# A change to a kernel

A Trainium2 kernel in raw Bass. Each change is traced through the code before it is run; then its result is given, and at the end why.

## The inputs

From the reference program:

~~~python
D_MODEL = 1024
BATCH = 1
SEQ = 256
DEPTH = 2
N_MIXERS = 4
RMS_EPS = 1e-6
LN_EPS = 1e-5
MLA_HEADS = 16
MLA_Q_RANK = 384
MLA_KV_RANK = 256
MLA_NOPE = 64
MLA_ROPE = 32
MLA_V = 64
ROPE_BASE = 10000.0
Q_BLOCK = 128
LRU_WIDTH = D_MODEL
LRU_HEADS = 8
LRU_HEAD_DIM = LRU_WIDTH // LRU_HEADS
CONV_WIDTH = 4
LRU_C = 8.0
POOL_WINDOWS = (2, 4, 8, 16)
POOL_GROUP = D_MODEL // len(POOL_WINDOWS)
GMLP_WIDTH = D_MODEL
GMLP_GROUPS = 4
GMLP_GROUP_DIM = GMLP_WIDTH // GMLP_GROUPS
GMLP_CHUNK = 128
D_FF = 3584
N_EXPERTS = 8
TOP_K = 2
MOE_BLOCK = 256
kernel_name = "hybrid_interleaved_mla_rglru_pool_gmlp_moe"
~~~

The reference program's inputs, by name, type and shape:

~~~text
x: float32 [1, 256, 1024]
positions: int32 [1, 256]
norm_mix: float32 [2, 1024]
norm_ffn: float32 [2, 1024]
norm_final: float32 [1024]
mla_w_in: float32 [1, 1024, 672]
mla_q_norm: float32 [1, 384]
mla_kv_norm: float32 [1, 256]
mla_w_uq: float32 [1, 384, 1536]
mla_w_ukv: float32 [1, 256, 2048]
mla_w_o: float32 [1, 1024, 1024]
lru_w_in: float32 [1, 1024, 2048]
lru_conv_w: float32 [1, 4, 1024]
lru_conv_b: float32 [1, 1024]
lru_w_a: float32 [1, 8, 128, 128]
lru_b_a: float32 [1, 1024]
lru_w_x: float32 [1, 8, 128, 128]
lru_b_x: float32 [1, 1024]
lru_lam: float32 [1, 1024]
lru_w_out: float32 [1, 1024, 1024]
pool_w_grp: float32 [0, 4, 256, 256]
pool_scale: float32 [0, 1024]
gmlp_w_in: float32 [0, 1024, 2048]
gmlp_ln_g: float32 [0, 1024]
gmlp_ln_b: float32 [0, 1024]
gmlp_w_s: float32 [0, 4, 128, 128]
gmlp_b_s: float32 [0, 4, 128]
gmlp_w_out: float32 [0, 1024, 1024]
ffn_w_gate: float32 [1, 1024, 3584]
ffn_w_up: float32 [1, 1024, 3584]
ffn_w_down: float32 [1, 3584, 1024]
moe_w_router: float32 [1, 1024, 8]
moe_w_gate: float32 [1, 8, 1024, 3584]
moe_w_up: float32 [1, 8, 1024, 3584]
moe_w_down: float32 [1, 8, 3584, 1024]
~~~

## The kernel

This version passes the check below. Parts that the changes do not touch are left out, as marked.

~~~python
from contextlib import ExitStack
import numpy as np
import concourse.bass as bass
from concourse import mybir
F32 = mybir.dt.float32
F32R = mybir.dt.float32r
BF16 = mybir.dt.bfloat16
I32 = mybir.dt.int32
ALU = mybir.AluOpType
ACT = mybir.ActivationFunctionType
AX = mybir.AxisListType.X
P = 128
BANK = 512
# ... lines 14 to 16 left out
def trunk(nc, x, positions, norm_mix, norm_ffn, norm_final, mla_w_in, mla_q_norm, mla_kv_norm,
# ... lines 18 to 20 left out
    T, D = x.shape[1], x.shape[2]
    TT, KT = T // P, D // P
# ... lines 23 to 26 left out
    HEADS, V = 16, 64
    NOPE = V
    QK = NOPE + ROPE
    SCALE = float(QK) ** -0.5
    F = ffn_w_gate.shape[2]
    E = moe_w_router.shape[2]
    STEPS = F // BANK
    BLOCKS = 3
    SLOT_TOKENS = 32 * BLOCKS
    SLOTS = 6
    RING = 14
    UNIT = 2048
    CONV = lru_conv_w.shape[1]
    assert T == 256 and D == 1024 and F % BANK == 0 and LAT == 672
    with ExitStack() as ctx:
        def sb(stack, name, shape, dt):
            return stack.enter_context(nc.sbuf_tensor(name, shape, dt))
        def sem(name):
            return ctx.enter_context(nc.semaphore(name))
        raw = sb(ctx, "raw", [P, SLOTS, UNIT], F32)
# ... lines 47 to 49 left out
        par = sb(ctx, "par", [P, 64], F32)
# ... lines 51 to 58 left out
        psum = ctx.enter_context(nc.psum_tensor("psum", [P, 8, BANK], F32))
        with ExitStack() as split:
# ... lines 61 to 70 left out
            with ExitStack() as s:
                gain_ffn = sb(s, "gain_ffn", [P, D], F32)
                xn_ffn = sb(s, "xn_ffn", [P, TT, D], F32)
                xTh_ffn = sb(s, "xTh_ffn", [P, KT, T], F32R)
                xTl_ffn = sb(s, "xTl_ffn", [P, KT, T], F32R)
                hid_f = sb(s, "hid_f", [P, TT, BANK], F32)
                hTh_f = sb(s, "hTh_f", [P, TT, 4, P], F32R)
                hTl_f = sb(s, "hTl_f", [P, TT, 4, P], F32R)
            with ExitStack() as s:
                gain_lru = sb(s, "gain_lru", [P, 2 * D], F32)
                xn_lru = sb(s, "xn_lru", [P, TT, D], F32)
                xTh_lru = sb(s, "xTh_lru", [P, KT, T], F32R)
# ... lines 83 to 91 stand in the diff
            xn_moe = sb(s, "xn_moe", [P, TT, D], F32)
            gain_moe = sb(s, "gain_moe", [P, D], F32)
            gain_out = sb(s, "gain_out", [P, D], F32)
            with ExitStack() as s2:
                xT_moe = sb(s2, "xT_moe", [P, KT, T], F32)
            with ExitStack() as s2:
                xn_out = sb(s2, "xn_out", [P, TT, D], F32)
            y_main = sb(s, "y_main", [SLOT_TOKENS, D], F32)
            y_sum = sb(s, "y_sum", [SLOT_TOKENS, D], F32)
            xg = sb(s, "xg", [P, KT, SLOT_TOKENS], F32)
            hT = sb(s, "hT", [P, 3, 4, SLOT_TOKENS], F32)
            hid = sb(s, "hid", [SLOT_TOKENS, BANK], F32)
            onehot = sb(s, "onehot", [P, TT, SLOT_TOKENS], F32)
            onehot_T = sb(s, "onehot_T", [SLOT_TOKENS, T], F32)
            before = sb(s, "before", [P, P], F32)
# ... lines 107 to 131 left out
        decay = gain_lru.rearrange("p (c t) -> p c t", t=T)
        drive = x_br[:, :, CONV - 1:]
        CB, BA, LAM = 32, 40, 56
        states = xn_lru.rearrange("p a (c t) -> p (a c) t", t=T)
        landed = [sem(f"landed{n}") for n in range(SLOTS)]
        hi_done = [sem(f"hi_done{n}") for n in range(SLOTS)]
        lo_done = [sem(f"lo_done{n}") for n in range(SLOTS)]
        used = [sem(f"used{n}") for n in range(SLOTS)]
# ... lines 140 to 145 stand in the diff
            return n % SLOTS, LRU_BASE + n // SLOTS + 1
        x_in = [sem(f"x_in{t}") for t in range(TT)]
        x_again = sem("x_again")
        gain_lat = sem("gain_lat")
        wx_landed = sem("wx_landed")
# ... lines 151 to 153 left out
        mult_in = sem("mult_in")
        mult_ready = sem("mult_ready")
# ... lines 156 to 203 left out
        pads = sem("pads")
# ... lines 205 to 207 left out
        xbr_copied = sem("xbr_copied")
        gate_ps = sem("gate_ps")
        gate_copied = sem("gate_copied")
        xc_ready = sem("xc_ready")
        xc_hi = sem("xc_hi")
# ... lines 213 to 225 stand in the diff
        xT_moe_v = sem("xT_moe_v")
        logit_ps = sem("logit_ps")
        top_diff = sem("top_diff")
        top_exp = sem("top_exp")
        mask_ready = sem("mask_ready")
        rank_ps = sem("rank_ps")
        plan_ready = sem("plan_ready")
        m_landed = landed + [sem(f"m_landed{n}") for n in range(SLOTS, RING)]
        m_used = used + [sem(f"m_used{n}") for n in range(SLOTS, RING)]
# ... lines 235 to 262 left out
        L_X, L_AX, L_G, L_OUT = 0, 4, 5, 9
# ... lines 264 to 273 left out
        def unit(t, s, b):
            return t[:, s, 0:UNIT // b * b].rearrange("p (a b) -> p a b", b=b)
        def load(sp, use, src):
            s, n = use
            if not isinstance(n, int) or n > 1:
                sp.wait_ge(lo_done[s], n - 1)
            a, b = src.shape[1], src.shape[2]
            dst = raw[:, s, 0:a * b].rearrange("p (a b) -> p a b", b=b)
            sp.dma_start(dst, src).then_inc(landed[s], 16)
        def split_hi(act, use, width=UNIT):
            s, n = use
            act.wait_ge(landed[s], n * 16)
            if not isinstance(n, int) or n > 1:
                act.wait_ge(used[s], n - 1)
            act.activation(w_hi[:, s, 0:width], raw[:, s, 0:width], ACT.Copy).then_inc(hi_done[s], 1)
        def split_lo(eng, use, width=UNIT):
            s, n = use
            eng.wait_ge(hi_done[s], n)
            eng.tensor_tensor(w_lo[:, s, 0:width], raw[:, s, 0:width], w_hi[:, s, 0:width].bitcast(F32),
                              ALU.subtract).then_inc(lo_done[s], 1)
# ... lines 294 to 296 left out
        def product(pe, out_ap, terms, start=True, stop=True, marks=(), units=()):
            marks, units = dict(marks), dict(units)
            for n, (sh, sl, mh, ml) in enumerate(terms):
                if n in units:
                    ready(pe, units[n])
                first, last = start and n == 0, stop and n == len(terms) - 1
                lone = dict(skip_group_check=True) if not (start and stop) else {}
                pe.matmul(out_ap, sh, mh, start=first, stop=False, **lone)
                pe.matmul(out_ap, sh, ml, start=False, stop=False, **lone)
                mm = pe.matmul(out_ap, sl, mh, start=False, stop=last, **lone)
                if n in marks:
                    mm.then_inc(marks[n], 1)
        def transpose_tokens(pe, phase, src):
            for t in range(TT):
                pe.wait_ge(xn_ready, TT * phase + t + 1)
                for h in range(2):
                    for a in range(4):
                        kt = 4 * h + a
                        mm = pe.transpose(psum[:, 2 * t + h, a * P:(a + 1) * P],
                                          src[:, t, kt * P:(kt + 1) * P], ident[:])
                    mm.then_inc(xT_ps, 1)
        def xT_high(act, phase, dst):
            for t in range(TT):
                for h in range(2):
                    act.wait_ge(xT_ps, 4 * phase + 2 * t + h + 1)
                    act.activation(dst[:, 4 * h:4 * h + 4, t * P:(t + 1) * P],
                                   psum[:, 2 * t + h].rearrange("p (a b) -> p a b", b=P),
                                   ACT.Copy).then_inc(xT_hi, 1)
        def xT_low(dve, phase, dst, high):
            for t in range(TT):
                for h in range(2):
                    dve.wait_ge(xT_hi, 4 * phase + 2 * t + h + 1)
                    area = (slice(None), slice(4 * h, 4 * h + 4), slice(t * P, (t + 1) * P))
                    dve.tensor_tensor(dst[area], psum[:, 2 * t + h].rearrange("p (a b) -> p a b", b=P),
                                      high[area].bitcast(F32), ALU.subtract).then_inc(xT_lo, 1)
# ... lines 332 to 346 left out
        def done(eng, n, j, u):
            s, lap = place(j, u)
            eng.wait_ge(m_used[s], laps(s, n, lap + 1))
        BANK_G, BANK_U, BANK_Y, BANK_T = 0, 1, (2, 3), (4, 5)
        MAIN_BANKS = [6, 7, 2, 3, 0, 1]
        QUARTERS = [slice(32 * n, 32 * (n + 1)) for n in range(4)]
        SLOT_ROWS = slice(0, SLOT_TOKENS)
        ITEMS = [(b, d) for d in range(2) for b in range(BLOCKS)]
        H_BUF = [0, 1, 0, 1, 0, 1, 2]
# ... lines 356 to 358 left out
        def _(sp):
            for t in range(TT):
                sp.dma_start(res[:, t, :], x[0, t * P:(t + 1) * P, :]).then_inc(x_in[t], 16)
# ... lines 362 to 365 left out
            sp.wait_ge(heads_over, 1)
            sp.dma_start(res[:], x[0].rearrange("(t p) d -> p t d", p=P)).then_inc(x_again, 16)
# ... lines 368 to 370 left out
            for n in range(len(lru_units)):
                s, c = lru_use(n)
                if n != L_AX:
                    load(sp, (s, c), lru_units[n])
                    continue
                sp.wait_ge(lo_done[s], c - 1)
                half = UNIT // 2
                sp.dma_start(raw[:, s, 0:half].rearrange("p (h j) -> p h j", j=P),
                             lru_w_a[0].rearrange("h i j -> i h j")).then_inc(landed[s], 16)
                sp.dma_start(raw[:, s, half:UNIT].rearrange("p (h j) -> p h j", j=P),
                             lru_w_x[0].rearrange("h i j -> i h j")).then_inc(wx_landed, 16)
            def expert_units(n, e, first, last):
                for at in range(first, last):
# ... lines 384 to 393 stand in the diff
                    sp.dma_start(ring(s).rearrange("p (a b) -> p a b", b=src.shape[2]), src).then_inc(m_landed[s], 16)
            def pass_units(n0):
                with sp.Fori(0, E - 1) as e:
                    expert_units(n0 + e, e, RING, len(UNITS))
# ... lines 398 to 401 left out
            sp.wait_ge(plan_ready, 1)
            n_pass = sp.value_load(n_pass_i[0:1, 0:1], min_val=1, max_val=3)
# ... lines 404 to 407 left out
            for t in range(TT):
                sp.wait_ge(out_ready, t + 1)
                sp.dma_start(out[0, t * P:(t + 1) * P, :], xn_out[:, t, :]).then_inc(stored, 16)
            sp.wait_ge(stored, 16 * TT)
        @block.gpsimd
        def _(pool):
            links = [0]
            def link(ins):
                links[0] += 1
                ins.then_inc(pool_link, 1)
                pool.wait_ge(pool_link, links[0])
# ... lines 419 to 435 left out
            roots = [0]
            def inverse_roots(at, width):
                roots[0] += 1
                pool.wait_ge(var_ready, roots[0])
# ... lines 440 to 485 left out
            token_roots()
            with pool.Fori(0, STEPS) as i:
                split_lo(pool, (SLOTS - 1, i + FFN_BASE + 1))
            pool.wait_ge(xn_ready, 2 * TT)
# ... lines 490 to 498 stand in the diff
            pool.memset(ones[:], 1.0).then_inc(moe_const, 1)
            pool.memset(before[:], 1.0).then_inc(moe_const, 1)
            pool.wait_ge(moe_const, 2)
            pool.affine_select(out=before[:], in_=before[:], compare_op=ALU.is_gt, fill=0.0, base=0,
# ... lines 503 to 511 left out
        def _(act):
            def copy(dst, src):
                return act.activation(dst, src, ACT.Copy)
# ... lines 515 to 521 left out
            for t in range(TT):
                for b, (c0, c1) in enumerate([(0, BANK), (BANK, LAT)]):
                    if t == TT - 1 and b == 1:
                        act.wait_ge(used[mla_use(W_UQ - 1)[0]], 1)
                    else:
                        act.wait_ge(lat_ps, 2 * t + b + 1)
                    copy(latent[:, t, c0:c1], psum[:, 4 + 2 * t + b, 0:c1 - c0]).then_inc(lat_ready, 1)
# ... lines 529 to 535 left out
            for t in range(TT):
                for b in range(3):
                    if t == TT - 1 and b == 2:
                        act.wait_ge(used[mla_use(W_UKV - 1)[0]], mla_use(W_UKV - 1)[1])
# ... lines 540 to 545 left out
            for t in range(TT):
                for b in (0, 1):
                    act.wait_ge(kv_ps, 4 * t + b + 1)
                    src = psum[:, KV_BANKS[t][b]].rearrange("p (h c) -> p h c", h=4)
                    copy(k[:, t, 4 * b:4 * b + 4, 0:NOPE], src[:, :, 0:NOPE]).then_inc(kv_copied_a, 1)
# ... lines 551 to 554 left out
            def qk_copy(h):
                act.wait_ge(qkT_ps, h + 1)
                copy(qkT[0:QK, h % 2, :], psum[0:QK, h % 2, :]).then_inc(qkT_ready, 1)
            def exps(h):
                act.wait_ge(max_ready, h + 1)
                b = h % 2
                for r, (c0, c1) in enumerate([(0, P), (P, 3 * P)]):
                    act.activation(probs[:, b, c0:c1], probs[:, b, c0:c1], ACT.Exp, scale=SCALE,
                                   bias=nmx[:, 2 * b + r:2 * b + r + 1],
                                   accum_out=tot[:, 2 * b + r:2 * b + r + 1]).then_inc(exp_ready, 1)
            def pT_copy(h):
                act.wait_ge(probsT_ps, h + 1)
                copy(probs_T[:, h % 2, :], psum[:, 4 + h % 2, 0:3 * P]).then_inc(probsT_ready, 1)
            def o_high(g):
                act.wait_ge(o_ps, g + 1)
                copy(xTh_mla[:, g, :], psum[:, 6 + g % 2, 0:T]).then_inc(o_hi, 1)
# ... lines 571 to 582 left out
            act.activation(sp_t[:, 0], sp_t[:, 1], ACT.Exp, scale=-1.0).then_inc(sp_exp, 1)
# ... lines 584 to 586 left out
            with act.Fori(0, STEPS) as i:
                split_hi(act, (4, i + FFN_BASE + 1))
                act.wait_ge(fg_ps, i + 1)
                act.activation(hid_f[:, 0], psum[:, 0], ACT.Tanh, scale=0.5).then_inc(f_tanh, 1)
                split_hi(act, (5, i + FFN_BASE + 1))
                act.wait_ge(used[1], i + FFN_BASE + 1)
                act.activation(hid_f[:, 1], psum[:, 2], ACT.Tanh, scale=0.5).then_inc(f_tanh, 1)
                for t in range(TT):
                    act.wait_ge(fT_ps, i * TT + t + 1)
                    copy(hTh_f[:, t], psum[:, 2 * t].rearrange("p (a b) -> p a b", b=P)).then_inc(fT_hi, 1)
                    for s in (2 * t, 2 * t + 1):
                        split_hi(act, (s, i + FFN_BASE + 2))
            s_ax = lru_use(L_AX)
            act.wait_ge(wx_landed, 16)
            split_hi(act, s_ax)
            xT_high(act, 2, xTh_lru)
            split_hi(act, lru_use(L_G))
            def x_copy(c):
                s, n = lru_use(L_X + c // 2)
                if c % 2 == 0:
                    act.wait_ge(xbr_ps, c // 2 + 1)
# ... lines 608 to 613 stand in the diff
                    act.wait_ge(ri_ps, c - 1)
                copy(xch[:, c % 2], states[:, c]).then_inc(xc_hi, 1)
            def sigmoids(c):
                if c < KT - 1:
                    act.wait_ge(ri_ps, c + 1)
                else:
                    act.wait_ge(used[s_ax[0]], s_ax[1])
# ... lines 621 to 626 stand in the diff
                    act.wait_ge(gate_ps, c // 2 + 1)
# ... lines 628 to 665 stand in the diff
                     psum[:, 2 * t].rearrange("p (a b) -> p a b", b=P)).then_inc(xT_moe_a, 1)
            act.wait_ge(top_diff, 1)
            act.activation(rs[:, 3], rs[:, 2], ACT.Exp).then_inc(top_exp, 1)
            act.wait_ge(plan_ready, 1)
            n_pass = act.value_load(n_pass_i[0:1, 0:1], min_val=1, max_val=3)
            def xg_copy_a(n):
                act.wait_ge(xg_ps, 2 * n + 1)
                copy(xg[:, 0:4, :], psum[:, BANK_T[0], 0:4 * SLOT_TOKENS].rearrange("p (a b) -> p a b", b=SLOT_TOKENS)
# ... lines 674 to 683 left out
            def tanh(n, j):
                done(act, n, j, 1)
                act.activation(hid[:], psum[SLOT_ROWS, BANK_G], ACT.Tanh, scale=0.5).then_inc(m_tanh, 1)
# ... lines 687 to 705 left out
        def _(pe):
# ... lines 707 to 709 left out
            for t in range(TT):
# ... lines 711 to 714 left out
                for b, (c0, c1) in enumerate([(0, BANK), (BANK, LAT)]):
                    terms, marks, units = [], {}, {}
                    last = t == TT - 1 and b == 1
# ... lines 718 to 731 left out
            for t in range(TT):
                pe.wait_ge(c_ready, 2 * (t + 1))
                for b, n in enumerate([4, 1]):
                    for a in range(n):
                        col = (4 * b + a) * P
                        mm = pe.transpose(psum[:, 2 * t + b, a * P:(a + 1) * P],
                                          latent[:, t, col:col + P], ident[:])
                    mm.then_inc(c_ps, 1)
            def up_projection(first, tiles, k0, banks, done):
                for t in range(TT):
                    pe.wait_ge(c_lo_s, 2 * (t + 1))
                    for b, bank in enumerate(banks[t]):
                        terms, marks, units = [], {}, {}
                        last = t == TT - 1 and b == len(banks[t]) - 1
# ... lines 746 to 768 left out
            def transpose_qk(h):
                if h >= 2:
                    pe.wait_ge(qkT_ready, h - 1)
                for n, src in enumerate([q[:, 0, h], q[:, 1, h], k[:, 0, h], k[:, 1, h]]):
                    mm = pe.transpose(psum[0:QK, h % 2, n * P:(n + 1) * P], src, ident[:])
                mm.then_inc(qkT_ps, 1)
# ... lines 775 to 782 left out
            def transpose_probs(h):
# ... lines 784 to 786 left out
                for n in range(3):
                    mm = pe.transpose(psum[:, 4 + h % 2, n * P:(n + 1) * P],
                                      probs[:, h % 2, n * P:(n + 1) * P], ident[:])
                mm.then_inc(probsT_ps, 1)
            def values(h):
# ... lines 792 to 798 left out
                mm = pe.matmul(psum[r:r + V, 6 + g % 2, P:T], v[:, 1, h * V:(h + 1) * V], p_[:, T:3 * P],
                               start=False, stop=True)
                if h % 2 == 1:
                    mm.then_inc(o_ps, 1)
# ... lines 803 to 805 left out
            for i in range(HEADS + 4):
                if 0 <= i - 3 < HEADS:
                    transpose_probs(i - 3)
                if 0 <= i - 4:
                    values(i - 4)
                if 0 <= i - 1 < HEADS:
# ... lines 812 to 818 stand in the diff
                        last = t == TT - 1 and b == 1
                        for a in range(KT):
                            s = use(first + a // 2)[0]
                            if t == 0 and b == 0 and a % 2 == 0:
                                units[a] = use(first + a // 2)
                            tok, cols = slice(t * P, (t + 1) * P), slice(b * BANK, (b + 1) * BANK)
                            terms.append((hT[:, a, tok], lT[:, a, tok], unit(w_hi, s, D)[:, a % 2, cols],
                                          unit(w_lo, s, D)[:, a % 2, cols]))
                            if last and a % 2 == 1:
# ... lines 828 to 840 stand in the diff
            transpose_tokens(pe, 1, xn_ffn)
            pe.wait_ge(xT_lo, 8)
            for b in range(4):
                pe.matmul(psum[:, 4 + b, 0:P], zeros[:], zeros[:], start=True, stop=False, skip_group_check=True)
            with pe.Fori(0, STEPS) as i:
                def half_layer(w, t, bank, marks):
                    units = {4 * h: (2 * w + h, i + FFN_BASE + 1) for h in range(2)} if t == 0 else {}
                    tok = slice(t * P, (t + 1) * P)
                    product(pe, psum[:, bank], [
                        (xTh_ffn[:, a, tok], xTl_ffn[:, a, tok], unit(w_hi, 2 * w + a // 4, BANK)[:, a % 4],
                         unit(w_lo, 2 * w + a // 4, BANK)[:, a % 4]) for a in range(KT)], marks=marks, units=units)
                def transpose_hidden(t):
                    pe.wait_ge(f_hid, i * TT + (t + 1))
                    for a in range(4):
                        mm = pe.transpose(psum[:, 2 * t, a * P:(a + 1) * P], hid_f[:, t, a * P:(a + 1) * P], ident[:])
                    mm.then_inc(fT_ps, 1)
                def down(t, b, marks):
                    units = {2 * h: (4 + h, i + FFN_BASE + 1) for h in range(2)} if t == 0 and b == 0 else {}
# ... lines 859 to 877 left out
            def channels(first, c, bank, done):
                s, n = lru_use(first + c // 2)
                if c % 2 == 0:
                    ready(pe, (s, n))
                cols = slice((c % 2) * P, (c % 2 + 1) * P)
                product(pe, psum[:, bank, 0:T], [
                    (unit(w_hi, s, 256)[:, a, cols], unit(w_lo, s, 256)[:, a, cols], xTh_lru[:, a], xTl_lru[:, a])
                    for a in range(KT)], marks={KT - 1: done if c % 2 == 0 else used[s]})
            def gates_of(c):
                s, n = lru_use(L_AX)
                if c == 0:
                    ready(pe, (s, n))
                if c >= 2:
                    pe.wait_ge(ri_ready, 2 * c - 2)
                pe.wait_ge(xc_lo, c + 1)
                for g in range(2):
                    wg_hi = unit(w_hi, s, P)[:, g * KT + c]
                    wg_lo = unit(w_lo, s, P)[:, g * KT + c]
# ... lines 896 to 915 stand in the diff
            pe.wait_ge(wr_in, 16)
            for t in range(TT):
                for a in range(KT):
                    for rows_q in QUARTERS:
                        c0 = t * P + rows_q.start
                        mm = pe.matmul(psum[rows_q, 4 + t, 0:E], xT_moe[:, a, c0:c0 + 32], wr[:, a], start=a == 0,
                                       stop=a == KT - 1, tile_position=(0, rows_q.start))
                mm.then_inc(logit_ps, 1)
# ... lines 924 to 933 left out
            def tile(rows_q, bank, cols, stationary, moving, start, stop):
                return pe.matmul(psum[rows_q, bank, cols], stationary, moving, start=start, stop=stop,
                                 tile_position=(0, rows_q.start), skip_group_check=True)
            def gather(n):
                pe.wait_ge(onehot_ready, n * 2 + 2)
                for a in range(KT):
                    cols = slice((a % 4) * SLOT_TOKENS, (a % 4 + 1) * SLOT_TOKENS)
                    for t in range(TT):
                        for rows_q in QUARTERS:
                            c0 = a * P + rows_q.start
                            mm = tile(rows_q, BANK_T[a // 4], cols, xn_moe[:, t, c0:c0 + 32], onehot[:, t],
                                      start=t == 0, stop=t == TT - 1)
                    if a % 4 == 3:
                        mm.then_inc(xg_ps, 1)
            def combine(i):
                t, d = i // 2, i % 2
                for rows_q in QUARTERS:
                    c0 = t * P + rows_q.start
                    mm = tile(rows_q, BANK_T[1], slice(0, BANK), onehot_T[:, c0:c0 + 32], y_sum[:, d * BANK:(d + 1) * BANK],
                              start=True, stop=True)
                mm.then_inc(comb_ps, 1)
# ... lines 955 to 958 left out
            def down_side(j, a, d, start, stop=False):
                for b in range(BLOCKS):
                    mm = tile(QUARTERS[b], BANK_Y[d], slice(0, BANK), hT[:, H_BUF[j], a, QUARTERS[b]],
# ... lines 962 to 966 left out
            def expert(n, first=False, last=False):
# ... lines 968 to 970 left out
                for j in range(STEPS):
# ... lines 972 to 974 left out
                    for r in range(18):
# ... lines 976 to 989 left out
                        if r < 16:
# ... lines 991 to 994 left out
                            for b in range(BLOCKS):
                                mm = tile(QUARTERS[b], (BANK_G, BANK_U)[w], slice(0, BANK), xg[:, a, QUARTERS[b]],
                                          weights(j, u, BANK)[:, a % 4], start=a == 0, stop=a == KT - 1)
                            if a % 4 == 3:
                                mm.then_inc(m_used[place(j, u)[0]], 1)
                        elif has_p:
# ... lines 1001 to 1005 left out
                            mm = down_side(pj, 3, d, start=pj == 0, stop=pj == STEPS - 1)
                            if d == 1 and pj == STEPS - 1:
                                mm.then_inc(side_ps, 1)
                        if r < 6 and has_q:
                            mm = down_main(qj, 2, r, start=False, stop=qj == STEPS - 1)
# ... lines 1011 to 1014 left out
                        if r >= 6 and has_p:
# ... lines 1016 to 1018 left out
                            mm = down_main(pj, a, i, start=pj == 0 and a == 0)
                            if r == 17:
                                mm.then_inc(m_used[place(pj, 4)[0]], 1)
            def last_down(n):
                step, j = n * STEPS, STEPS - 1
                for i in range(6):
                    mm = down_main(j - 1, 2, i, start=False)
# ... lines 1026 to 1029 left out
                for i, (a, d) in enumerate([(a, d) for a in (0, 1, 3) for d in range(2)]):
                    mm = down_side(j, a, d, start=False, stop=a == 3)
# ... lines 1032 to 1035 left out
                    mm = down_main(j, 2, i, start=False, stop=True)
# ... lines 1037 to 1054 left out
        def _(dve):
            links = [0]
            var_count = [0]
            def link(ins):
                links[0] += 1
                ins.then_inc(link_s, 1)
                dve.wait_ge(link_s, links[0])
                return ins
# ... lines 1063 to 1129 left out
            for t in range(TT):
                for b, n in enumerate([4, 1]):
                    dve.wait_ge(c_hi_s, 2 * t + b + 1)
                    area = (slice(None), slice(4 * b, 4 * b + n), slice(t * P, (t + 1) * P))
                    dve.tensor_tensor(c_lo[area], psum[:, 2 * t + b, 0:n * P].rearrange("p (a b) -> p a b", b=P),
                                      c_hi[area].bitcast(F32), ALU.subtract).then_inc(c_lo_s, 1)
# ... lines 1136 to 1139 left out
            for t in range(TT):
                for b in (2, 3):
                    if t == TT - 1 and b == 3:
                        dve.wait_ge(used[mla_use(W_O - 1)[0]], mla_use(W_O - 1)[1])
# ... lines 1144 to 1169 left out
            def o_low(g):
                dve.wait_ge(o_hi, g + 1)
                dve.tensor_tensor(xTl_mla[:, g, :], psum[:, 6 + g % 2, 0:T], xTh_mla[:, g, :].bitcast(F32),
                                  ALU.subtract).then_inc(o_lo, 1)
# ... lines 1174 to 1182 left out
            def add_projection(t, done, last_use):
                for b in range(2):
                    if t == TT - 1 and b == 1:
                        dve.wait_ge(used[last_use[0]], last_use[1])
                    else:
                        dve.wait_ge(done, 2 * t + b + 1)
# ... lines 1189 to 1192 left out
            dve.scalar_tensor_tensor(out=sp_t[:, 1], in0=par[:, LAM:LAM + KT], scalar=-1.0,
                                     in1=par[:, LAM:LAM + KT], op0=ALU.mult, op1=ALU.max).then_inc(sp_in, 1)
            link(dve.tensor_scalar(sp_t[:, 2], par[:, LAM:LAM + KT], -1.0, 0.0, ALU.mult, ALU.max))
            dve.wait_ge(sp_exp, 1)
            link(dve.tensor_scalar(sp_t[:, 3], sp_t[:, 0], 2.0, None, ALU.add))
            link(dve.reciprocal(sp_t[:, 3], sp_t[:, 3]))
            link(dve.tensor_tensor(sp_t[:, 3], sp_t[:, 0], sp_t[:, 3], ALU.mult))
            link(dve.tensor_tensor(sp_t[:, 4], sp_t[:, 3], sp_t[:, 3], ALU.mult))
            link(dve.memset(sp_t[:, 5], 0.0))
            for n in range(9, 0, -1):
                link(dve.scalar_tensor_tensor(out=sp_t[:, 5], in0=sp_t[:, 5], scalar=1.0 / (2 * n + 1),
                                              in1=sp_t[:, 4], op0=ALU.add, op1=ALU.mult))
            link(dve.scalar_tensor_tensor(out=sp_t[:, 5], in0=sp_t[:, 5], scalar=1.0, in1=sp_t[:, 3],
                                          op0=ALU.add, op1=ALU.mult))
# ... lines 1207 to 1219 stand in the diff
                                         op0=ALU.add, op1=ALU.mult).then_inc(f_mid, 1)
            def f_times_up(i, t):
                dve.wait_ge(f_mid, i * TT + (t + 1))
                if t == 0:
                    dve.wait_ge(fu_ps, i + 1)
                else:
                    dve.wait_ge(used[3], i + FFN_BASE + 1)
                dve.scalar_tensor_tensor(out=hid_f[:, t], in0=hid_f[:, t], scalar=0.5, in1=psum[:, 2 * t + 1],
                                         op0=ALU.mult, op1=ALU.mult).then_inc(f_hid, 1)
            def f_hT_low(i, t):
                dve.wait_ge(fT_hi, i * TT + (t + 1))
# ... lines 1231 to 1237 stand in the diff
                f_hT_low(i, 0)
                split_lo(dve, (0, i + FFN_BASE + 2))
# ... lines 1240 to 1247 stand in the diff
                else:
                    dve.wait_ge(used[5], FFN_BASE + STEPS)
                for b in range(2):
                    r = res[:, t, b * BANK:(b + 1) * BANK]
                    link(dve.tensor_tensor(r, r, psum[:, 4 + 2 * t + b], ALU.add))
# ... lines 1253 to 1263 stand in the diff
                                                   op0=ALU.mult, op1=ALU.add)
                    if w < CONV - 1:
                        link(ins)
                ins.then_inc(xc_ready, 1)
            def xc_low(c):
# ... lines 1269 to 1300 stand in the diff
                    dve.wait_ge(gelu_ready, 1)
# ... lines 1302 to 1312 stand in the diff
            for t in range(TT):
                dve.wait_ge(xT_ps, 4 * 3 + 2 * t + 2)
                dve.tensor_copy(xT_moe[:, 4:8, t * P:(t + 1) * P],
                                psum[:, 2 * t + 1].rearrange("p (a b) -> p a b", b=P)).then_inc(xT_moe_v, 1)
# ... lines 1317 to 1334 left out
            dve.tensor_tensor(rs[:, 2], rs[:, 1], rs[:, 0], ALU.subtract).then_inc(top_diff, 1)
            dve.tensor_tensor(rt[:, 6], rt[:, 2], rt[:, 4], ALU.add).then_inc(mask_ready, 1)
# ... lines 1337 to 1350 left out
            dve.scalar_tensor_tensor(out=n_pass_i[:], in0=rs[0:1, 6, 0:1], scalar=2 * FULL, in1=rs[0:1, 6, 1:2],
                                     op0=ALU.is_gt, op1=ALU.add).then_inc(plan_ready, 1)
# ... lines 1353 to 1363 left out
            def silu(step):
                dve.wait_ge(m_tanh, step + 1)
                dve.scalar_tensor_tensor(out=hid[:], in0=hid[:], scalar=1.0, in1=psum[SLOT_ROWS, BANK_G],
                                         op0=ALU.add, op1=ALU.mult).then_inc(m_mid, 1)
# ... lines 1368 to 1388 left out
            def sums(n):
                dve.wait_ge(main_ready, n * 6 + 6)
                dve.wait_ge(side_ps, n + 1)
                for d in range(2):
                    cols = slice(d * BANK, (d + 1) * BANK)
                    dve.tensor_tensor(y_sum[:, cols], y_main[:, cols], psum[SLOT_ROWS, BANK_Y[d]],
                                      ALU.add).then_inc(y_ready_m, 1)
            def add_result(n, e, i):
# ... lines 1397 to 1399 left out
                dve.scalar_tensor_tensor(out=r, in0=psum[:, BANK_T[1]], scalar=gates[:, t, bass.ds(e, 1)],
                                         in1=r, op0=ALU.mult, op1=ALU.add).then_inc(added, 1)
# ... lines 1402 to 1457 left out
~~~

## The check

Each version is built for the chip and then run in the instruction-level simulator with its race detector on. The run must end, and the outputs must be finite and agree with the reference within bounds. A version can fail by a data race, a semaphore race, a deadlock, NaN or inf, wrong values, a read of memory that it has not written, or a refusal by the build. The simulator fills memory that was never written with NaN and refuses most reads of bytes that still belong to an earlier tile.

## Change 1, to the kernel above

~~~diff
--- before.py
+++ after.py
@@ -83,9 +83,10 @@
                 xTl_lru = sb(s, "xTl_lru", [P, KT, T], F32R)
                 gate_br = sb(s, "gate_br", [P, KT, T], F32)
                 x_br = sb(s, "x_br", [P, KT, CONV - 1 + T], F32)
+                with ExitStack() as s2:
+                    a_sq = sb(s2, "a_sq", [P, KT // 2, T], F32)
                 xch = sb(s, "xch", [P, 2, T], F32R)
                 xcl = sb(s, "xcl", [P, 2, T], F32R)
-                a_sq = sb(s, "a_sq", [P, T], F32)
                 sp_t = sb(s, "sp_t", [P, 8, KT], F32)
         with ExitStack() as s:
             raw_more = sb(s, "raw_more", [P, 2 * SLOTS, UNIT], F32)
@@ -140,6 +141,7 @@
         FFN_BASE = 2
         LRU_BASE = FFN_BASE + STEPS
         MOE_BASE = [LRU_BASE + (13 - s + SLOTS - 1) // SLOTS for s in range(SLOTS)]
+        SPLIT_USES = [LRU_BASE + (9 - s + SLOTS - 1) // SLOTS for s in range(SLOTS)]
         def mla_use(n):
             return n % SLOTS, n // SLOTS + 1
         def lru_use(n):
@@ -213,13 +215,12 @@
         xc_lo = sem("xc_lo")
         ri_ps = sem("ri_ps")
         ri_ready = sem("ri_ready")
-        log_a = sem("log_a")
+        tap_ready = sem("tap_ready")
+        drive_ready = sem("drive_ready")
         a_ready = sem("a_ready")
         state_ready = sem("state_ready")
         gelu_ready = sem("gelu_ready")
         y_ready = sem("y_ready")
-        yT_hi = sem("yT_hi")
-        yT_lo = sem("yT_lo")
         out_ps = sem("out_ps")
         wr_in = sem("wr_in")
         xT_moe_a = sem("xT_moe_a")
@@ -384,10 +385,12 @@
                     j, u = UNITS[at]
                     s, lap = place(j, u)
                     if isinstance(n, int) and n * LAPS + lap == 0:
-                        if s < SLOTS:
+                        if s < SLOTS and MOE_BASE[s] > SPLIT_USES[s]:
+                            sp.wait_ge(used[s], MOE_BASE[s])
+                        elif s < SLOTS:
                             sp.wait_ge(lo_done[s], MOE_BASE[s])
                         else:
-                            sp.wait_ge(used[(s - SLOTS) % SLOTS], MOE_BASE[(s - SLOTS) % SLOTS])
+                            sp.wait_ge(used[s % SLOTS], SPLIT_USES[s % SLOTS])
                     else:
                         sp.wait_ge(m_used[s], laps(s, n, lap))
                     src = moe_v[u // 2][e, u % 2, j]
@@ -490,9 +493,7 @@
             gain(3, gain_lru[:, 0:D], norm_mix[1])
             pool.memset(x_br[:, :, 0:CONV - 1], 0.0).then_inc(pads, 1)
             token_roots()
-            for n in [L_AX] + [L_G + i for i in range(4)] + [L_OUT + i for i in range(4)]:
-                split_lo(pool, lru_use(n))
-            pool.wait_ge(yT_lo, 2)
+            pool.wait_ge(y_ready, 2)
             gain(4, gain_moe[:], norm_ffn[1])
             gain(5, gain_out[:], norm_final)
             pool.dma_start(wr[:], moe_w_router[0].rearrange("(k p) e -> p k e", p=P)).then_inc(wr_in, 16)
@@ -608,6 +609,11 @@
                 else:
                     act.wait_ge(used[s], n)
                 copy(x_br[:, c, CONV - 1:], psum[:, c % 2, 0:T]).then_inc(xbr_copied, 1)
+                if c == 0:
+                    act.wait_ge(pads, 1)
+                act.wait_ge(xbr_copied, c + 1)
+                act.activation(states[:, c], x_br[:, c, 0:T], ACT.Identity, scale=par[:, c:c + 1],
+                               bias=par[:, CB + c:CB + c + 1]).then_inc(tap_ready, 1)
             def xc_high(c):
                 act.wait_ge(xc_ready, c + 1)
                 if c > 1:
@@ -621,6 +627,13 @@
                 for g, dst in enumerate([decay[:, c], drive[:, c]]):
                     act.activation(dst, psum[:, 2 + c % 2, g * T:(g + 1) * T], ACT.Sigmoid,
                                    bias=par[:, BA + g * KT + c:BA + g * KT + c + 1]).then_inc(ri_ready, 1)
+            def tanhs(h):
+                for c in range(4 * h, 4 * h + 4):
+                    act.wait_ge(drive_ready, c + 1)
+                    act.activation(states[:, c], decay[:, c], ACT.Tanh, scale=sp_t[:, 1, c:c + 1]).then_inc(a_ready, 1)
+            def decays(h):
+                for c in range(4 * h, 4 * h + 4):
+                    act.activation(decay[:, c], decay[:, c], ACT.Exp, scale=sp_t[:, 7, c:c + 1]).then_inc(a_ready, 1)
             def gate_out(c, func):
                 s, n = lru_use(L_G + c // 2)
                 if c % 2 == 0:
@@ -628,38 +641,41 @@
                 else:
                     act.wait_ge(used[s], n)
                 act.activation(gate_br[:, c, :], psum[:, 4 + c % 4, 0:T], func).then_inc(gate_copied, 1)
-            SPLITS = {2: L_G + 1, 4: L_G + 2, 6: L_G + 3, 8: L_OUT, 9: L_OUT + 1, 10: L_OUT + 2}
-            for i in range(KT + 3):
-                if i < KT:
-                    x_copy(i)
-                if 0 <= i - 1 < KT:
-                    xc_high(i - 1)
-                if 0 <= i - 3 < KT:
-                    sigmoids(i - 3)
+            def roots(h):
+                act.wait_ge(mult_in, h + 1)
+                act.activation(states[:, 4 * h:4 * h + 4], states[:, 4 * h:4 * h + 4],
+                               ACT.Sqrt).then_inc(mult_ready, 1)
+            SPLITS = {3: L_G + 1, 5: L_G + 2, 7: L_G + 3}
+            for i in range(KT):
+                x_copy(i)
+                if 0 <= i - 2:
+                    xc_high(i - 2)
+                if 0 <= i - 4:
+                    sigmoids(i - 4)
                 if i in SPLITS:
                     split_hi(act, lru_use(SPLITS[i]))
+            xc_high(KT - 2)
+            sigmoids(4)
+            xc_high(KT - 1)
+            sigmoids(5)
+            tanhs(0)
+            gate_out(0, ACT.Copy)
+            sigmoids(6)
+            gate_out(1, ACT.Copy)
+            sigmoids(7)
+            gate_out(2, ACT.Copy)
+            decays(0)
+            gate_out(3, ACT.Copy)
+            tanhs(1)
+            decays(1)
             for h in range(2):
-                s4 = slice(4 * h, 4 * h + 4)
-                act.wait_ge(log_a, 4 * h + 4)
-                act.activation(states[:, s4], decay[:, s4], ACT.Tanh, scale=-1.0).then_inc(a_ready, 1)
-                act.activation(decay[:, s4], decay[:, s4], ACT.Exp).then_inc(a_ready, 1)
-            for c in range(4):
-                gate_out(c, ACT.Copy)
-            for h in range(2):
-                act.wait_ge(mult_in, 4 * h + 4)
-                act.activation(states[:, 4 * h:4 * h + 4], states[:, 4 * h:4 * h + 4],
-                               ACT.Sqrt).then_inc(mult_ready, 1)
-            gate_out(4, ACT.Gelu_apprx_tanh)
+                roots(h)
             act.wait_ge(gate_copied, 4)
             act.activation(gate_br[:, 0:4], gate_br[:, 0:4], ACT.Gelu_apprx_tanh).then_inc(gelu_ready, 1)
+            gate_out(4, ACT.Gelu_apprx_tanh)
             gate_out(5, ACT.Gelu_apprx_tanh)
-            split_hi(act, lru_use(L_OUT + 3))
             gate_out(6, ACT.Gelu_apprx_tanh)
             gate_out(7, ACT.Gelu_apprx_tanh)
-            act.wait_ge(y_ready, 1)
-            copy(xTh_lru[:, 0:4, :], states[:, 0:4, :]).then_inc(yT_hi, 1)
-            act.wait_ge(y_ready, 2)
-            copy(xTh_lru[:, 4:8, :], states[:, 4:8, :]).then_inc(yT_hi, 1)
             for t in range(TT):
                 act.wait_ge(xT_ps, 4 * 3 + 2 * t + 1)
                 copy(xT_moe[:, 0:4, t * P:(t + 1) * P],
@@ -812,7 +828,7 @@
                     scores(i - 1)
                 if i < HEADS:
                     transpose_qk(i)
-            def out_projection(use, first, hT, lT, done, rest=None):
+            def out_projection(use, first, hT, lT, done):
                 for t in range(TT):
                     for b in range(2):
                         terms, marks, units = [], {}, {}
@@ -828,13 +844,7 @@
                                 marks[a] = used[s]
                         if not last:
                             marks[KT - 1] = done
-                        if t == 0 and b == 0 and rest is not None:
-                            product(pe, psum[:, 0], terms[0:4], stop=False, units={0: units[0], 2: units[2]})
-                            pe.wait_ge(*rest)
-                            product(pe, psum[:, 0], terms[4:8], start=False, marks={3: done},
-                                    units={0: units[4], 2: units[6]})
-                        else:
-                            product(pe, psum[:, 2 * t + b], terms, marks=marks, units=units)
+                        product(pe, psum[:, 2 * t + b], terms, marks=marks, units=units)
             pe.wait_ge(o_lo, HEADS // 2)
             pe.wait_ge(probsT_ready, HEADS)
             out_projection(mla_use, W_O, xTh_mla, xTl_mla, proj_ps)
@@ -896,20 +906,38 @@
                     product(pe, psum[:, 2 + c % 2, g * T:(g + 1) * T],
                             [(wg_hi, wg_lo, xch[:, c % 2], xcl[:, c % 2])],
                             marks={} if g == 0 else {0: ri_ps if c < KT - 1 else used[s]})
-            for i in range(KT + 2):
+            for i in range(2 * KT):
                 if i < KT:
                     if i >= 2:
                         pe.wait_ge(xbr_copied, i - 1)
                     channels(L_X, i, i % 2, xbr_ps)
-                if i >= 2:
-                    gates_of(i - 2)
-            for c in range(KT):
-                if c >= 4:
-                    pe.wait_ge(gate_copied, c - 3)
-                channels(L_G, c, 4 + c % 4, gate_ps)
-            pe.wait_ge(yT_lo, 1)
+                else:
+                    c = i - KT
+                    if c >= 4:
+                        pe.wait_ge(gate_copied, c - 3)
+                    channels(L_G, c, 4 + c % 4, gate_ps)
+                if 0 <= i - 3 < KT:
+                    gates_of(i - 3)
             pe.wait_ge(ri_ready, 2 * KT)
-            out_projection(lru_use, L_OUT, xTh_lru, xTl_lru, out_ps, rest=(yT_lo, 2))
+            for h in range(2):
+                pe.wait_ge(y_ready, h + 1)
+                for t in range(TT):
+                    for b in range(2):
+                        last = t == TT - 1 and b == 1
+                        for a in range(4 * h, 4 * h + 4):
+                            s, n = lru_use(L_OUT + a // 2)
+                            if t == 0 and b == 0 and a % 2 == 0:
+                                pe.wait_ge(landed[s], n * 16)
+                            for rows_q in QUARTERS:
+                                c0 = t * P + rows_q.start
+                                mm = pe.matmul(psum[rows_q, 2 * t + b], states[:, a, c0:c0 + 32],
+                                               unit(raw, s, D)[:, a % 2, b * BANK:(b + 1) * BANK], start=a == 0,
+                                               stop=a == KT - 1, tile_position=(0, rows_q.start),
+                                               skip_group_check=True)
+                            if last and a % 2 == 1:
+                                mm.then_inc(used[s], 1)
+                        if h == 1 and not last:
+                            mm.then_inc(out_ps, 1)
             transpose_tokens(pe, 3, xn_moe)
             pe.wait_ge(xT_moe_a, TT)
             pe.wait_ge(xT_moe_v, TT)
@@ -1207,13 +1235,12 @@
             link(dve.scalar_tensor_tensor(out=sp_t[:, 6], in0=sp_t[:, 5], scalar=2.0, in1=sp_t[:, 2],
                                           op0=ALU.mult, op1=ALU.add))
             link(dve.tensor_scalar(sp_t[:, 7], sp_t[:, 6], -8.0, None, ALU.mult))
+            link(dve.tensor_scalar(sp_t[:, 1], sp_t[:, 6], 8.0, None, ALU.mult))
             dve.wait_ge(x_again, 16)
             for t in range(TT):
                 add_projection(t, proj_ps, mla_use(W_O + 3))
                 norm(t, xn_ffn, gain_ffn, gain_in[2])
             xT_low(dve, 1, xTl_ffn, xTh_ffn)
-            for s in (2, 3):
-                split_lo(dve, (s, FFN_BASE + 1))
             def f_silu(i, t):
                 dve.wait_ge(f_tanh, i * TT + (t + 1))
                 dve.scalar_tensor_tensor(out=hid_f[:, t], in0=hid_f[:, t], scalar=1.0, in1=psum[:, 2 * t],
@@ -1231,7 +1258,8 @@
                 dve.tensor_tensor(hTl_f[:, t], psum[:, 2 * t].rearrange("p (a b) -> p a b", b=P),
                                   hTh_f[:, t].bitcast(F32), ALU.subtract).then_inc(fT_lo, 1)
             with dve.Fori(0, STEPS) as i:
-                split_lo(dve, (4, i + FFN_BASE + 1))
+                for s in (2, 3, 4):
+                    split_lo(dve, (s, i + FFN_BASE + 1))
                 f_silu(i, 0)
                 f_times_up(i, 0)
                 f_silu(i, 1)
@@ -1240,8 +1268,6 @@
                 f_times_up(i, 1)
                 split_lo(dve, (1, i + FFN_BASE + 2))
                 f_hT_low(i, 1)
-                for s in (2, 3):
-                    split_lo(dve, (s, i + FFN_BASE + 2))
             for t in range(TT):
                 if t == 0:
                     dve.wait_ge(fd_ps, STEPS)
@@ -1253,11 +1279,7 @@
                 norm(t, xn_lru, gain_lru[:, 0:D], gain_in[3])
             xT_low(dve, 2, xTl_lru, xTh_lru)
             def conv(c):
-                dve.wait_ge(xbr_copied, c + 1)
-                if c == 0:
-                    dve.wait_ge(pads, 1)
-                link(dve.tensor_scalar(states[:, c], x_br[:, c, 0:T], par[:, c:c + 1], par[:, CB + c:CB + c + 1],
-                                       ALU.mult, ALU.add))
+                dve.wait_ge(tap_ready, c + 1)
                 for w in range(1, CONV):
                     ins = dve.scalar_tensor_tensor(out=states[:, c], in0=x_br[:, c, w:w + T],
                                                    scalar=par[:, w * KT + c:w * KT + c + 1], in1=states[:, c],
@@ -1269,32 +1291,25 @@
                 dve.wait_ge(xc_hi, c + 1)
                 dve.tensor_tensor(xcl[:, c % 2], states[:, c], xch[:, c % 2].bitcast(F32),
                                   ALU.subtract).then_inc(xc_lo, 1)
-            def drive_and_log(c):
+            def driven(c):
                 dve.wait_ge(ri_ready, 2 * c + 2)
-                link(dve.tensor_tensor(drive[:, c], drive[:, c], states[:, c], ALU.mult))
-                dve.tensor_scalar(decay[:, c], decay[:, c], sp_t[:, 7, c:c + 1], None,
-                                  ALU.mult).then_inc(log_a, 1)
-            for i in range(KT + 3):
-                if i < KT:
-                    conv(i)
-                if 0 <= i - 1 < KT:
-                    xc_low(i - 1)
-                if 0 <= i - 3 < KT:
-                    drive_and_log(i - 3)
-            for c in range(KT):
-                dve.wait_ge(a_ready, 2 * (c // 4 + 1))
-                link(dve.tensor_tensor(a_sq[:], decay[:, c], decay[:, c], ALU.mult))
-                dve.scalar_tensor_tensor(out=states[:, c], in0=a_sq[:], scalar=1.0, in1=states[:, c],
+                dve.tensor_tensor(drive[:, c], drive[:, c], states[:, c], ALU.mult).then_inc(drive_ready, 1)
+            def multiplier(h):
+                s4 = slice(4 * h, 4 * h + 4)
+                dve.wait_ge(a_ready, 8 * h + 8)
+                if h > 0:
+                    dve.wait_ge(mult_in, h)
+                link(dve.tensor_tensor(a_sq[:], decay[:, s4], decay[:, s4], ALU.mult))
+                dve.scalar_tensor_tensor(out=states[:, s4], in0=a_sq[:], scalar=1.0, in1=states[:, s4],
                                          op0=ALU.add, op1=ALU.mult).then_inc(mult_in, 1)
-                dve.wait_ge(mult_in, c + 1)
-            for h in range(2):
+            def recurrence(h):
                 s4 = slice(4 * h, 4 * h + 4)
                 dve.wait_ge(mult_ready, h + 1)
                 link(dve.tensor_tensor(drive[:, s4], drive[:, s4], states[:, s4], ALU.mult))
                 for c in range(4 * h, 4 * h + 4):
                     dve.tensor_tensor_scan(states[:, c], decay[:, c], drive[:, c], 0.0, ALU.mult,
                                            ALU.add).then_inc(state_ready, 1)
-            for h in range(2):
+            def gated(h):
                 s4 = slice(4 * h, 4 * h + 4)
                 dve.wait_ge(state_ready, 4 * h + 4)
                 if h == 0:
@@ -1302,11 +1317,28 @@
                 else:
                     dve.wait_ge(gate_copied, KT)
                 dve.tensor_tensor(states[:, s4], states[:, s4], gate_br[:, s4], ALU.mult).then_inc(y_ready, 1)
-            for h in range(2):
-                s4 = slice(4 * h, 4 * h + 4)
-                dve.wait_ge(yT_hi, h + 1)
-                dve.tensor_tensor(xTl_lru[:, s4], states[:, s4], xTh_lru[:, s4].bitcast(F32),
-                                  ALU.subtract).then_inc(yT_lo, 1)
+            for n in (L_X + 2, L_X + 3, L_AX):
+                split_lo(dve, lru_use(n))
+            SPLITS = {2: L_G, 5: L_G + 1, 7: L_G + 2}
+            for i in range(KT):
+                conv(i)
+                if 0 <= i - 1:
+                    xc_low(i - 1)
+                if 0 <= i - 4:
+                    driven(i - 4)
+                if i in SPLITS:
+                    split_lo(dve, lru_use(SPLITS[i]))
+            xc_low(KT - 1)
+            driven(4)
+            split_lo(dve, lru_use(L_G + 3))
+            for c in range(5, KT):
+                driven(c)
+            multiplier(0)
+            multiplier(1)
+            recurrence(0)
+            gated(0)
+            recurrence(1)
+            gated(1)
             for t in range(TT):
                 add_projection(t, out_ps, lru_use(L_OUT + 3))
                 norm(t, xn_moe, gain_moe, gain_in[4])
~~~

### Trace

1. Hunks in order.
 - `a_sq` grows to [P, 4, T] in a stack that closes at once, ahead of `xch`, `xcl` and `sp_t`.
 - `SPLIT_USES` is new.
 - `tap_ready` and `drive_ready` replace `log_a`; `yT_hi` and `yT_lo` go.
 - SP's first-lap ring waits change.
 - Pool loses its nine LRU splits; its wait before `gain(4, gain_moe[:], ...)` becomes `y_ready` 2.
 - ACT: tap 0 of the convolution, per-channel Tanh/Exp with scale operands, new order.
 - PE: gates lag by 3, gate channels interleave, and the LRU projection reads `states` and `raw` as fp32 in column tiles.
 - DVE: `sp_t[:, 1]` rewritten, splits moved in, batched multiplier, new order.

2. Does `a_sq` harm what shares its bytes? It takes 4*256*4 = 4096 bytes; `xch` and `xcl` take 2048 each, so it covers exactly those two and `sp_t` lies past it. `multiplier(0)` waits `a_ready` 8, which needs `decays(0)`. On ACT that follows `sigmoids(7)`, which waits `used[s_ax[0]]`, the mark of the last gate matmul. All reads of `xch` and `xcl` are over. `multiplier(1)` waits `mult_in` 1 before rewriting. No fault. `sp_t` moves down 1 KiB; at LRU offset 53344 it is above the 40 KiB FFN set. The MLA layout is left out.

3. SP counts, with STEPS = 7 and LRU_BASE = 9. `MOE_BASE` = 12,11,11,11,11,11. `SPLIT_USES` = 11,11,11,10,10,10. OUT units 9..12 are slots 3,4,5 at use 11 and slot 0 at use 12. Those four have MOE_BASE above SPLIT_USES and wait `used`, which PE raises with `if last and a % 2 == 1`. Slots 1 and 2 wait `lo_done` 11, from L_G+2 and L_G+3. OUT loads need `lo_done` 10 on slots 3, 4, 5 (L_X+3, L_AX, L_G) and 11 on slot 0 (L_G+1). All are supplied by DVE. Slots 6..13 wait for the last split use of the aliased buffer. The counts hold.

4. FFN splits. In trip 0 DVE does slots 2, 3, 4 at use 3; in trip 6, use 9. Use 10 of slots 2 and 3 follows the loop, and slots 0 and 1 reach use 10 in trip 6 through `FFN_BASE + 2`. ACT has done the high parts of slots 2 and 3 in the previous trip. Each use is split once.

5. Can the LRU order lock? PE: x channels 0, 1, 2, then channel 3 with gates 0, up to channel 7 with gates 4, G0 with gates 5, G1 with 6, G2 with 7.
 - ACT trip 4: x4, `xc_high(2)` needs `ri_ps` 1 (gates 0, needing `xc_lo` 1), then sigmoids 0.
 - Trip 7: x7 needs PE past gates 3, which needs `ri_ready` 4, from trips 4 and 5. `xc_high(5)` needs `ri_ps` 4, given.
 - Tail: `xc_high(6)` needs gates 4 (`ri_ready` 6, `xc_lo` 5); `xc_high(7)` needs gates 5 behind G0, whose low split DVE did in trip 2. Sigmoids 6 need G1; sigmoids 7 need G2, whose unit L_G+1 DVE split in trip 5.
 - DVE trip 6 `xc_low(5)` waits ACT trip 7, which needs only `conv(5)` and gates 3. Trip 7 `xc_low(6)` needs `conv(6)` and gates 4.
 - G4 needs `gate_copied` 1, G7 needs 4; ACT gives four before `tanhs(1)`.
No cycle appears.

6. Are the new operands and values right? `sp_t[:, 1]` becomes 8 times `sp_t[:, 6]` after `sp_exp`, so its ACT reader is finished. Tanh(8·sp·r) equals the old Tanh(−log a), and Exp uses −8·sp. Each [P, 1] scale matches ScalarE's form. Tap 0 waits `pads` and its own `xbr_copied`. `tanhs` overwrites `states[:, c]` after `drive_ready` c+1, the last DVE reader. `a_ready` reaches 8 and 16. The multiplier stays (a²+1)·tanh. `mult_in` counts 1 and 2. These agree.

7. PE projection: fp32 stationary 32 columns, moving 512, output one bank by one quadrant, `start` once per bank and quadrant. Banks 0..3 are free after `ri_ready` 16. `out_ps` gets 3, and the last wait is `used` slot 0 at 12. Legal and complete. Its stationary operand is now `states[:, a, c0:c0 + 32]`, live until the final matmuls.

8. Who else writes those bytes? `states` is `xn_lru.rearrange(...)`, 8 KiB at LRU offset 8 KiB, after `gain_lru` (2*D*4 = 8192). The later stack opens with `raw_more`, 2*6*2048*4 = 98304 bytes. `w_hi` and `w_lo` are 49152 each. They cannot live outside `split`: 48 KiB of `raw`, 96 of both and 96 of `raw_more` make 240 KiB, above the roughly 208 usable. So both stand under `split` before the LRU stack, and `raw_more` covers them exactly, which SP's waits on `used[s % SLOTS]` agree with. Then `xn_moe` (8 KiB) lies on `gain_lru`, that is `decay`, and `gain_moe` plus `gain_out` (4 KiB each) lie on `xn_lru`, that is `states`. Their declarations are in left-out lines, so a further tensor under `split` could shift this; the old `yT_lo` 2, meaning the last read of `states`, fits the plain layout.

9. What orders the gain DMAs against PE? Pool runs `pool.wait_ge(y_ready, 2)`, then `gain(4, gain_moe[:], norm_ffn[1])` and `gain(5, gain_out[:], norm_final)`. PE runs `pe.wait_ge(y_ready, h + 1)` and, for h = 1, reads `states[:, 4..7]` in 4*4*4 = 64 matmuls. Both start from the same increment. `gain_out` covers exactly channels 4..7; `gain_moe` covers 0..3, which the h = 0 matmuls may still be reading. No printed wait on `out_ps` or `used` stands between. The helper's body is left out; its callers place the buffer-free waits before the call, as with `xn_ready` before `gain(3, ...)`. Before the change the PE operands were `xTh_lru` and `xTl_lru`, elsewhere, so the wait sufficed. Now DMA writes and matmul reads of the same SBUF bytes are unordered.

10. Other late writers: DVE's norm writes `xn_moe` on `decay`, finished with after the scans. `xT_moe` lies on `xTh_lru`, unread by then. The first-lap ring loads wait `used`, or `lo_done` for slots 1 and 2. Nothing else collides.

11. Weighing: the counts, deadlock paths, operands and arithmetic hold. The one fault is the gain broadcast over `states` while the projection still reads them, unordered on every schedule; spoiled values would only follow from it. The forecast is a data race, with the hidden layout of `split` and the hidden helper as the remaining doubt.

Verdict before the run: it fails with a data race (chance of passing: 13 in 100).

### Result

The version failed with a data race.

~~~text
RaceCondition: Single-core race (core 0)
WRITE(gain_moe) without proper synchronization with prior op READ(xn_lru) which is PE instruction #2047, but this WRITE is only synchronized with PE instructions through #2030. The current op is SDMA packets on SWDGE queue 0 (qPoolDynamic) engines 0,1,2,3,4,5,6,7,8,9,10,11,12,13,14,15 (#11 on engine 0).
Prior Instruction I-3018 :  PE Matmult out=[dt.float32@psum_set+512:[[4096, 32], [1, 512]]] in=[dt.float32@raw_set+6656:[[12288, 128], [1, 512]], dt.float32@xn_lru_set:[[2048, 128], [1, 32]]] start_tensor_calc=True stop_tensor_calc=False tile_size=(128, 32) tile_position=(0, 0) 
Current Instruction I-941 :  PL DMACopy wait:S[y_ready]>=2 out=[dt.float32@gain_moe_set:[[1024, 128], [1, 1024]]] in=[dt.float32@in_norm_ffn_set+1024:[[0, 128], [1, 1024]]] queue=qPoolDynamic mode=Copy oob_is_err=True cce_op=AluOpType.bypass single_packet=False ant_dge_precooked=False  update:S[gain_in4]+=16
~~~

## Trying a fix

Step 9 found it. WRITE(gain_moe), a Pool DMA waiting `y_ready` 2, meets READ(xn_lru), PE #2047, a projection matmul; its wait covers PE only through #2030. A repair can make Pool wait for the last such matmul, marked by `used` slot 0 at 12, which covers `gain_out` too.

~~~diff
--- before.py
+++ after.py
@@ -495,4 +495,5 @@
             token_roots()
             pool.wait_ge(y_ready, 2)
+            pool.wait_ge(used[lru_use(L_OUT + 3)[0]], lru_use(L_OUT + 3)[1])
             gain(4, gain_moe[:], norm_ffn[1])
             gain(5, gain_out[:], norm_final)
~~~

The last projection matmul alone brings `used[0]` to 12, and PE completes its matmuls in order, so both gain loads follow every read of `states`. That matmul needs neither gain, and DVE asks for `gain_in[4]` only after `add_projection`, so no cycle arises. Later increments of `used[0]` come from PE too, in order. The remaining risk is a second fault hidden behind this race, in the reordered recurrence or the overlaid expert buffers. Chance of passing: 86 in 100.

The patched version passed the check.

The run confirms that the added wait orders the gain loads after the projection reads; nothing was run on a chip. The patch cures the fault and keeps the change. The old `y_ready` wait is now redundant, since PE passes it first. Given up is overlap: `gain_moe`, which needs only the h = 0 matmuls finished, and the `wr` load now wait for the h = 1 matmuls too. Another place to mend is the layout, by moving the gains off `xn_lru`.

## Why change 1 failed

The rule comes from the message and the code: `y_ready` 2 proves the operand written, not read. Before, PE read `xTh_lru` and `xTl_lru`, and Pool waited for `yT_lo` 2, raised after the last read of `states`.

A chip could be harmed: the Trainium skill's overview calls unsynchronised access to the same memory a real hazard. The `gain_out` DMA races the 64 matmuls released by that same increment.

The trace in hindsight. The forecast was right. Step 9 decided it, on the layout of step 8. Step 8 inferred where `w_hi` and `w_lo`, whose declarations are not printed, stand, and step 9 took the body of `gain` to hold no wait on PE. The message bears out both where it matters. The reported pair is the case step 9 gave second, channels 0..3 still being read by h = 0. The `gain_out` overlap with channels 4..7 was named too; the message does not report it, and the patched version's wait stands ahead of both loads. The step 5 and step 3 counts recount correctly, and the passing run met no deadlock there.

To carry over. When a change makes an engine read a buffer directly instead of a copy, check every later tensor laid over that buffer: its write must be ordered after the new last read, and a semaphore that only says the buffer was written does not show that.
